# A change to a kernel

A Trainium2 kernel in raw Bass. Each change is traced through the code before it is run; then its result is given, and at the end why.

## The inputs

From the reference program:

~~~python
D_MODEL = 1024
BATCH = 1
SEQ = 512
DEPTH = 2
GRID_W = 64
CTX_LEN = 256
HEAD_DIM = 64
ATTN_HEADS = 8
KV_HEADS = 2
Q_PER_KV = ATTN_HEADS // KV_HEADS
ATTN_WIDTH = ATTN_HEADS * HEAD_DIM
KV_WIDTH = KV_HEADS * HEAD_DIM
WINDOW = 128
BLOCK = 128
FOURIER_GROUPS = 4
FOURIER_GROUP_DIM = 64
FOURIER_WIDTH = FOURIER_GROUPS * FOURIER_GROUP_DIM
CONV_GROUPS = 4
CONV_WIDTH = 256
CONV_TAPS = 3
MIX_WIDTH = ATTN_WIDTH + FOURIER_WIDTH + CONV_WIDTH
PROJ_SIZES = (ATTN_WIDTH, KV_WIDTH, KV_WIDTH, ATTN_WIDTH,
              FOURIER_WIDTH, FOURIER_WIDTH,
              CONV_WIDTH, CONV_WIDTH, CONV_WIDTH, CONV_WIDTH)
PROJ_WIDTH = 2 * ATTN_WIDTH + 2 * KV_WIDTH + 2 * FOURIER_WIDTH + 4 * CONV_WIDTH
ROPE_FREQS = HEAD_DIM // 4
ROPE_BASE = 10000.0
NORM_EPS = 1e-6
A_HEADS = 6
A_PAIRS = ((128, 1), (512, 4), (2048, 16))
B_HEADS = 4
B_QK_DIM = 32
B_V_DIM = 2 * B_QK_DIM
C_HEADS = 6
C_Q_LORA = 256
C_KV_LORA = 128
C_NOPE = 64
C_ROPE = 32
C_V = 64
ROPE_THETA = 10000.0
def setup_inputs(seed=0):
    out = dict(first_inputs(seed))
    for name, value in second_inputs(seed + 1).items():
        if name != "x":
            out[name + "_2"] = value
    return out
def setup_inputs(seed=0):
    import zlib
    import numpy as np
    out = dict(_drawn_inputs(seed))
    spreads = {}
    factors = {'b_mod': 2.918,
     'sink': 8.0,
     'conv_b': 8.0,
     'q_norm_g_2': 8.0,
     'kv_norm_g_2': 8.0,
     'diff_lambda_2': 7.142,
     'subln_g_2': 6.466}
    for name, (base, spread) in spreads.items():
        noise = np.random.default_rng([zlib.crc32(name.encode()), seed]).standard_normal(out[name].shape)
        drawn = base * np.exp(spread * noise) if base else spread * noise
        out[name] = __import__('jax').numpy.asarray(drawn.astype(out[name].dtype))
    for name, factor in factors.items():
        out[name] = (out[name] * factor).astype(out[name].dtype)
    return out
~~~

## The kernel

This version passes the check below. Parts that the changes do not touch are left out, as marked.

~~~python
from contextlib import ExitStack
import numpy as np
import concourse.bass as bass
from concourse import mybir
F32 = mybir.dt.float32
F32R = mybir.dt.float32r
ALU = mybir.AluOpType
ACT = mybir.ActivationFunctionType
AX_X = mybir.AxisListType.X
P = 128
D = 1024
KD = D // P
SEQ, CTX, DEPTH = 512, 256, 2
XT, CT = SEQ // P, CTX // P
TOK = SEQ + CTX
NT = XT + CT
HD = 64
# ... lines 18 to 20 left out
FC = FF // P
A_HEADS, B_HEADS, C_HEADS = 6, 4, 6
# ... lines 23 to 30 left out
ROPE = 32
QC = HD + ROPE
class Signal:
    def __init__(self, nc, ctx, seen, name):
        self.sem = ctx.enter_context(nc.semaphore(name))
        self.seen = seen.setdefault(name, {})
        self.count = 0
    def nth(self, key, by=1):
        self.count += by
        self.seen[key] = self.count
        return by
    def name_latest(self, key):
        self.seen[key] = self.count
    def at(self, key):
        return self.seen.get(key, 1)
    def after(self, key):
        return self.sem, self.at(key)
def _constants():
# ... lines 49 to 58 left out
    def rotation(n, half):
        r = np.zeros((n, n), f)
        for i in range(n):
            first = (i % (2 * half)) < half
# ... lines 63 to 67 left out
    c["cos2"] = np.ascontiguousarray(np.tile(np.cos(ang2).T, (P // 16, 1)).astype(f))
# ... lines 69 to 102 left out
def _program(nc, I, out, seen):
    ctx = ExitStack()
    with ctx:
        base = -(-nc.sbuf_base // 64) * 64
        names = {}
        def at(name, shape, off, dt=F32):
            n = 4 * int(np.prod(shape[1:]))
            assert base + off + n <= nc.sbuf_usable_end, (name, off, n)
            names[name] = (off, n)
            return nc.alloc_sbuf_tensor_at(name, shape, dt, offset=base + off)
# ... lines 113 to 121 left out
        ident = put("ident", [P, P])
# ... lines 123 to 135 left out
        small = put("small", [P, 3, 8])
# ... lines 137 to 179 left out
        assert 4 * (2 * 5 * P + KVH * TOK) <= 4 * 4 * TOK
# ... lines 181 to 185 left out
        assert names["ga"][0] + names["ga"][1] - mix_at >= 4 * NT * D
        assert names["cb"][0] + names["cb"][1] - names["gf"][0] >= 16 * D
        off = res_c_at
        g_hi = put("g_hi", [P, KD, SEQ], F32R)
# ... lines 190 to 196 stand in the diff
        ao = put("ao", [P, XT, D])
        tmp_c = at("tmp_c", [P, 2, SEQ], ao2_at)
        cq_hi = at("cq_hi", [P, 2, SEQ], ao2_at + 8 * SEQ, F32R)
# ... lines 200 to 203 left out
        qa = put("qa", [P, A_HEADS, SEQ])
        ka = put("ka", [P, 3, SEQ])
        va = put("va", [P, XT, 384])
        bq = put("bq", [P, 2 * B_HEADS, SEQ], F32R)
        bk = put("bk", [P, 2 * B_HEADS, SEQ], F32R)
        vb = put("vb", [P, XT, 256])
        strips = put("strips", [P, B_HEADS + A_HEADS - 1, SEQ])
        c_in = at("c_in", [P, XT, 416], names["strips"][0] + 4 * B_HEADS * SEQ)
        cos2 = put("cos2", [P, SEQ])
        sin2 = put("sin2", [P, SEQ])
        subln = put("subln", [P, HD])
        dlam = put("dlam", [P, 4 * 32])
        sums = put("sums", [P, 64])
        recips = put("recips", [P, 64])
# ... lines 218 to 223 stand in the diff
        off = ao2_at + 4 * 4 * SEQ
        hid_hi = put("hid_hi", [P, FC, SEQ], F32R)
        hid_lo = put("hid_lo", [P, FC, SEQ], F32R)
        tmp_f = at("tmp_f", [P, 4, SEQ], ao2_at)
        rr = at("rr", [A_HEADS + B_HEADS, SEQ + P], uf_at)
        hot = at("hot", [BUCKETS + 2, SEQ + P], uf_at + 4 * (SEQ + P))
        junk = at("junk", [P, D], uf_at)
        ps = ctx.enter_context(nc.psum_tensor("ps", [P, 8, 512], F32))
        ps_flat = ps[:].rearrange("p b n -> p (b n)")
        row = nc.dram_tensor("bias_row", [A_HEADS + B_HEADS, SEQ + P], F32).ap()
        scratch = nc.dram_tensor("bias_rows", [A_HEADS + B_HEADS, P * (SEQ + P)], F32).ap()
# ... lines 235 to 253 left out
        s_hi = Signal(nc, ctx, seen, "hi")
        s_hi_c = Signal(nc, ctx, seen, "hi_c")
        s_ht = Signal(nc, ctx, seen, "ht")
# ... lines 257 to 262 stand in the diff
        s_lat_t = Signal(nc, ctx, seen, "lat_t")
        s_latn = Signal(nc, ctx, seen, "latn")
        s_layer_consts = Signal(nc, ctx, seen, "layer_consts")
# ... lines 266 to 268 left out
        s_mixed = Signal(nc, ctx, seen, "mixed")
# ... lines 270 to 277 left out
        s_o_out = Signal(nc, ctx, seen, "o_out")
        s_ones = Signal(nc, ctx, seen, "ones")
        s_paired = Signal(nc, ctx, seen, "paired")
        s_probs = Signal(nc, ctx, seen, "probs")
        s_proj = Signal(nc, ctx, seen, "proj")
        s_padded = Signal(nc, ctx, seen, "padded")
        s_pt = Signal(nc, ctx, seen, "pt")
# ... lines 285 to 294 left out
        s_scored = Signal(nc, ctx, seen, "scored")
        s_scores = Signal(nc, ctx, seen, "scores")
# ... lines 297 to 306 left out
        s_tile_lo = Signal(nc, ctx, seen, "tile_lo")
        s_turned = Signal(nc, ctx, seen, "turned")
# ... lines 309 to 357 left out
        CHUNKS = (5, 6, 7, 0, 1, 2, 3, 4)
# ... lines 359 to 406 left out
        splits = [what for what, _, is_split in stream if is_split]
# ... lines 408 to 414 left out
        for n, (_, loads, _) in enumerate(stream):
# ... lines 416 to 431 left out
        VB = []
# ... lines 433 to 443 left out
        def units1(l):
            u = []
            for h in range(HEADS):
                b = HD * (h // 4)
                for i in range(XT + (CT if l < DEPTH - 1 else 0)):
                    ctx_v = [v1[:, XT + j, b:b + HD] for j in range(CT)]
                    if i < XT:
# ... lines 451 to 459 left out
                        vs = [v1[:, j, b:b + HD] for j in range(lo, hi + 1)] + ctx_v
                        mask = band_last[:] if i == XT - 1 else band_mid[:, P if i == 0 else 0:]
                    else:
                        keys, vs, mask = [(0, SEQ, CTX)], ctx_v, band_mid[:, 3 * P:]
# ... lines 464 to 468 left out
        def strip(head):
            if head < A_HEADS - 1:
                return strips[:, B_HEADS + head, :]
            if head == A_HEADS - 1:
                return strips_g[:, 1, :]
            return strips[:, head - A_HEADS, :]
        SLOT_ORDER = (3, 0, 2, 1)
        def units2():
            def unit(kind, h, i, q, k, v, mask, at_col):
                n = P * (i + 1)
                return dict(kind=kind, head=h, i=i, n=n, q=q[:, P * i:P * i + P], k=k[:, 0:n], vs=[v[:, j, HD * h:HD * h + HD] for j in range(i + 1)],
                            mask=mask[:, 384 - P * i:SEQ], col=at_col + HD * h, second=False, first=False)
            pairs, others = [], []
            for h in range(B_HEADS):
                for i in SLOT_ORDER:
                    two = [unit("b", h, i, bq[:, 2 * h + m, :], bk[:, 2 * h + m, :], vb, strip(A_HEADS + h), 384) for m in range(2)]
                    two[0]["first"], two[1]["second"] = True, True
                    pairs.append(two)
# ... lines 487 to 493 stand in the diff
                upto = (n + 1) * 40 // len(pairs[2:])
                half = (upto - done) // 2
# ... lines 496 to 551 stand in the diff
        def slots(y):
            return sc, pt, 1024, (2, 1, 1, 4)
        block = ctx.enter_context(nc.Block())
        @block.sync
        def _(sp):
            for dst, src in vectors[::2]:
                sp.dma_start(dst, src).then_inc(s_vectors.sem, 16)
            for n, (what, loads, _) in enumerate(stream):
                if n >= RAW:
                    sp.wait_ge(s_tile_lo.sem, s_tile_lo.at(stream[n - RAW][0]))
                    if stream[n - RAW][0] in shared:
                        sp.wait_ge(s_shared_lo.sem, s_shared_lo.at(stream[n - RAW][0]))
                if what == (0, "bc"):
                    sp.wait_ge(s_bias_row.sem, 16)
                    for h in range(A_HEADS + B_HEADS):
                        sp.dma_start(scratch[h].rearrange("(p n) -> p n", n=SEQ + P),
                                     row[h:h + 1, :].broadcast_to((P, SEQ + P))).then_inc(s_bias_rows.sem, 16)
# ... lines 569 to 572 left out
                    sp.dma_start(res_c[:], I["ctx"][0].rearrange("(t p) d -> p t d", p=P)).then_inc(s_x_landed.sem, 16)
# ... lines 574 to 589 left out
        def _(pool):
            pool.memset(ones[:], 1.0).then_inc(s_ones.sem, s_ones.nth(0))
            pool.memset(wf[:], 0.0).then_inc(s_wf_zero.sem, s_wf_zero.nth(0))
            for i, what in enumerate(splits):
                if what == (1, "q", 0):
                    for t in range(NT - 1):
                        x_ = res[:, t, :] if t < XT else res_c[:, t - XT, :]
                        pool.wait_ge(s_y_gated.sem, s_y_gated.at((0, t)))
                        pool.tensor_tensor(x_, x_, y1[:, t, :], ALU.add).then_inc(s_x_final.sem, s_x_final.nth((0, t)))
                if what[1] == "kv":
                    for k in range(KD):
# ... lines 601 to 606 stand in the diff
                    e = min(b, a + PIECE)
                    pool.tensor_tensor(w_lo[:, i % SPLIT, a:e], raw_of(what)[:, a:e], w_hi[:, i % SPLIT, a:e].bitcast(F32),
                                       ALU.subtract).then_inc(s_tile_lo.sem, s_tile_lo.nth(what))
        @block.scalar
        def _(act):
            todo = list(splits)
            def split_next(a=0, b=TILE):
# ... lines 614 to 617 left out
                if a == 0:
                    if i >= SPLIT:
                        act.wait_ge(s_mm.sem, s_mm.at(("tile", splits[i - SPLIT])))
                    wait_landed(act, what)
                act.activation(w_hi[:, i % SPLIT, a:b], raw_of(what)[:, a:b], ACT.Copy).then_inc(s_tile_hi.sem, s_tile_hi.nth(what))
# ... lines 623 to 630 left out
            def hi_rows(turned, y, what, t):
                for g in range(2):
                    act.wait_ge(turned.sem, turned.at((y, t, g)))
                    act.activation(g_hi[:, 4 * g:4 * g + 4, P * t:P * t + P], ps[:, bank_of(what, t) + g, :].rearrange("p (c n) -> p c n", c=4),
                                   ACT.Copy).then_inc(s_hi.sem, s_hi.nth((y, what, t, g)))
# ... lines 636 to 673 left out
            for l in range(DEPTH):
# ... lines 675 to 689 left out
                for k in range(KD):
                    act.wait_ge(s_mod_x.sem, s_mod_x.at((l, k)))
                    act.activation(tmp_x[:, k, :], ps[:, 4 + k % 2, 0:CTX], ACT.Identity, scale=mod_a[:, 1, k:k + 1],
                                   bias=mod[:, 1, k:k + 1]).then_inc(s_mod_c.sem, s_mod_c.nth((l, k)))
# ... lines 694 to 761 left out
                                             ACT.Copy).then_inc(s_four_out.sem, s_four_out.nth((l, i, "ctx")))
# ... lines 763 to 823 left out
            for l in range(DEPTH):
# ... lines 825 to 854 left out
                for what, dst, scale in (("bq", bq, -32 ** -0.5), ("bk", bk, 1.0)):
                    for c in range(2):
# ... lines 857 to 859 left out
                        for m in range(4):
                            for other in (0, 2 if what == "bq" else 1):
                                to = 32 * ((m + other) % 4)
                                act.activation(dst[to:to + 32, 4 * c + m, :], ps[32 * m:32 * m + 32, BB[what][c], :], ACT.Copy,
                                               scale=scale).then_inc(s_b_hi.sem, s_b_hi.nth((y, what, c, m, other > 0)))
# ... lines 865 to 868 left out
                def a_out(i):
                    act.wait_ge(s_mm.sem, s_mm.at((y, "a", i)))
                    if i < 3:
                        act.activation(qa[0:HD, 2 * i, :], ps[0:HD, AB[i], :], ACT.Copy, scale=-HD ** -0.5).then_inc(s_proj.sem, s_proj.nth((y, "a half", i)))
                        act.activation(qa[HD:P, 2 * i + 1, :], ps[HD:P, AB[i], :], ACT.Copy, scale=-HD ** -0.5).then_inc(s_proj.sem, s_proj.nth((y, "a", i)))
                    else:
                        act.activation(ka[:, i - 3, :], ps[:, AB[i], :], ACT.Copy).then_inc(s_proj.sem, s_proj.nth((y, "a", i)))
                for j in range(3):
                    if j == 2:
                        for i in range(3):
                            act.wait_ge(s_lat.sem, s_lat.at((y, i)))
                            act.activation(cq_hi[:, i, :] if i < 2 else ckv_hi[:], tmp_c[:, i % 2, :], ACT.Copy).then_inc(s_hi.sem, s_hi.nth((y, "c", i)))
# ... lines 881 to 884 left out
                for t in range(XT):
                    act.wait_ge(s_mm.sem, s_mm.at((y, "av", 1, t)))
                    act.activation(va[:, t, :], ps[:, 2 * t + 1, 0:384], ACT.Copy).then_inc(s_proj.sem, s_proj.nth((y, "av", 1, t)))
                act.activation(qr[HD:QC, 1, :], ps[HD:QC, 2, :], ACT.Copy).then_inc(s_proj.sem, s_proj.nth((y, "kr")))
                act.dma_start(strips_g[:, 0, :], I["causal"]).then_inc(s_causal.sem, s_causal.nth(y, 16))
                for g, n in ((0, P), (1, HD)):
                    act.wait_ge(s_mm.sem, s_mm.at((y, "qr", g)))
                    act.activation(qr[0:n, g, :], ps[0:n, 4 * g, :], ACT.Copy, scale=-QC ** -0.5).then_inc(s_proj.sem, s_proj.nth((y, "qr", g)))
                for h in range(A_HEADS):
                    load_strip(h, s_strips)
                for what, dst, scale in (("kn", kc, 1.0), ("qn", qc, -QC ** -0.5)):
                    for c in range(3):
                        act.wait_ge(s_mm.sem, s_mm.at((y, what, c)))
                        for g in range(2):
                            act.activation(dst[0:HD, 2 * c + g, :], ps[HD * g:HD * g + HD, CB[what][c], :], ACT.Copy, scale=scale).then_inc(s_proj.sem, s_proj.nth((y, what, c, g)))
# ... lines 900 to 920 stand in the diff
                    if step == 10:
                        split_next(TILE // 2, TILE)
                    if step == B_DONE + 4:
                        root((y, "sub"), 0, 16)
                    if step - 1 in turn_at:
# ... lines 926 to 937 stand in the diff
                split_next()
                for t in range(XT):
# ... lines 940 to 948 left out
                for j in range(FC):
# ... lines 950 to 952 left out
                    act.activation(hid_hi[:, j, :], tmp_f[:, 2 + j % 2, :], ACT.Copy).then_inc(s_hi.sem, s_hi.nth((y, "f", j)))
                    split_next()
                act.wait_ge(s_lo.sem, s_lo.at((y, "f", FC - 1)))
                act.wait_ge(s_hi.sem, s_hi.at((y, "f", FC - 1)))
# ... lines 957 to 972 left out
        def _(pe):
# ... lines 974 to 980 left out
            def left(what):
# ... lines 982 to 1006 left out
            def mod_fm(what):
                i = mod_at[what]
                l, _, j = what
# ... lines 1010 to 1025 left out
                        pe.wait_ge(s_q_lo.sem, s_q_lo.at((y, u["head"])))
# ... lines 1027 to 1072 left out
            for l in range(DEPTH):
# ... lines 1074 to 1203 left out
                        pe.wait_ge(s_four_out.sem, s_four_out.at((l, 1, c if part == 0 else "ctx")))
# ... lines 1205 to 1213 left out
                before = []
# ... lines 1215 to 1280 left out
            for l in range(DEPTH):
# ... lines 1282 to 1365 left out
                for g, n in ((0, P), (1, HD)):
                    up_q(4 * g, P * g, n, ("qr", g)).then_inc(s_mm.sem, s_mm.nth((y, "qr", g)))
                for c in range(3):
                    b = CB["kn"][c]
                    pe.wait_ge(*emptied[b])
                    emptied[b] = s_proj.after((y, "kn", c, 1))
                    mm3(ps[:, b, :], both_parts(ukv, lambda r: r[:, P * c:P * c + P]), both_parts(CKV, lambda r: r[:]),
                        True, True).then_inc(s_mm.sem, s_mm.nth((y, "kn", c)))
                for g, n in ((0, P), (1, QC)):
                    pe.wait_ge(*emptied[ROTB[g]])
                    emptied[ROTB[g]] = s_roped.after((y, g))
                    pe.wait_ge(s_proj.sem, s_proj.at((y, "qr", g)))
                    pe.matmul(ps[0:n, ROTB[g], :], rot[0:n, 0:n], qr[0:n, g, :], start=True, stop=True).then_inc(s_rot.sem, s_rot.nth((y, g)))
                for c in range(3):
                    up_q(CB["qn"][c], C_HEADS * ROPE + P * c, P, ("qn", c, 1)).then_inc(s_mm.sem, s_mm.nth((y, "qn", c)))
                for t in range(XT):
                    b = VCB[t]
                    pe.wait_ge(*emptied[b])
                    emptied[b] = s_proj.after((y, "vc", t))
# ... lines 1385 to 1452 stand in the diff
                        if kh == 0:
                            pe.wait_ge(*emptied[4 + t])
                            emptied[4 + t] = s_resid.after((y, 1, 0, t))
                        for k in range(4):
                            if t == 0:
                                pe.wait_ge(s_lo.sem, s_lo.at((y, "m", CHUNKS[4 * kh + k])))
                            m = mm3(ps[:, 4 + t, :], both_parts(G, lambda r: r[:, 4 * kh + k, P * t:P * t + P]),
# ... lines 1460 to 1466 stand in the diff
                    if len(ws) == kh:
                        ws.append(both_parts(begin((y, "o", 1, kh)), lambda r: r.rearrange("p (k c) -> p k c", k=4)))
                    if kh == 0:
# ... lines 1470 to 1475 left out
                    if t == XT - 1:
                        left((y, "o", 1, kh))
# ... lines 1478 to 1522 left out
                last = (FC // 2 - 2, FC // 2 - 1)
# ... lines 1524 to 1536 left out
        def _(dve):
            V = nc.vector
            def step(ins):
                ins.then_inc(s_dve_step.sem, s_dve_step.nth("latest"))
                dve.wait_ge(s_dve_step.sem, s_dve_step.count)
# ... lines 1542 to 1544 left out
            def lo_part(dst, src, hi, key, wait_key):
                dve.wait_ge(s_hi.sem, s_hi.at(wait_key))
                V.tensor_tensor(dst, src, hi.bitcast(F32), ALU.subtract).then_inc(s_lo.sem, s_lo.nth(key))
# ... lines 1548 to 1574 left out
                        V.tensor_tensor_reduce(s_[:, i % n_b, 0:n], ps_flat[:, o0:o0 + n], u["mask"], 1.0,
                                               u["sink"], ALU.add, ALU.min,
                                               small[:, 0, i % 8:i % 8 + 1]).then_inc(s_scored.sem, s_scored.nth((y, i)))
# ... lines 1578 to 1588 left out
            def mods_out(l, a, b, key):
                dve.wait_ge(s_mod.sem, s_mod.at((l, "mod", b // 2 - 1)))
                for s in range(2):
                    p_ = ps[:, 7, 256 + 64 * l + 2 * a:256 + 64 * l + 2 * b].rearrange("p (c s) -> p s c", s=2)[:, s, :]
# ... lines 1593 to 1622 left out
            for l in range(DEPTH):
# ... lines 1624 to 1668 left out
                cw, bias = VB[l]["conv_w"], VB[l]["conv_b"]
# ... lines 1670 to 1749 left out
            for l in range(DEPTH):
# ... lines 1751 to 1765 left out
                V.tensor_scalar(ssq[:, 4:8], ssq[:, 4:8], 1.0 / 128, EPS, ALU.mult, ALU.add).then_inc(s_var.sem, s_var.nth((y, "c")))
# ... lines 1767 to 1770 left out
                V.memset(qa[HD:P, 0::2, :], 0.0).then_inc(s_padded.sem, s_padded.nth(y))
                V.memset(qa[0:HD, 1::2, :], 0.0).then_inc(s_padded.sem, s_padded.nth(y))
                for what, dst, scale in (("bq", bq, -32 ** -0.5), ("bk", bk, 1.0)):
                    for c in range(2):
                        for m in range(4):
                            dve.wait_ge(s_b_hi.sem, s_b_hi.at((y, what, c, m, True)))
                            for other in (1, 3) if what == "bq" else (2, 3):
                                own, to = slice(32 * m, 32 * m + 32), 32 * ((m + other) % 4)
                                hi = dst[own, 4 * c + m, :].bitcast(F32)
                                V.scalar_tensor_tensor(dst[to:to + 32, 4 * c + m, :], ps[own, BB[what][c], :], scale, hi,
                                                       ALU.mult, ALU.subtract).then_inc(s_b_lo.sem, s_b_lo.nth((y, what, c)))
                for i in range(3):
# ... lines 1783 to 1785 left out
                    V.tensor_scalar(tmp_c[:, i % 2, :], ps[:, b, :], vec_t[:, gain:gain + 1], None, ALU.mult).then_inc(s_lat.sem, s_lat.nth((y, i)))
                    dve.wait_ge(s_lat.sem, s_lat.at((y, i)))
                    hi, lo = (cq_hi[:, i, :], cq_lo[:, i, :]) if i < 2 else (ckv_hi[:], ckv_lo[:])
                    lo_part(lo, tmp_c[:, i % 2, :], hi, (y, "c", i), (y, "c", i))
                dve.wait_ge(s_lo.sem, s_lo.at((y, "c", 2)))
                R = slice(HD, QC)
# ... lines 1792 to 1802 stand in the diff
                def sub_norm(st):
# ... lines 1804 to 1811 stand in the diff
                        V.tensor_scalar(ssq[:, 0:16], ssq[:, 0:16], 1.0 / HD, 1e-5, ALU.mult, ALU.add).then_inc(s_var.sem, s_var.nth((y, "sub")))
                    if st == B_DONE + 6:
                        inverse((y, "sub"), 0, 16)
                        step(V.tensor_scalar(rstd[:, 0:16], rstd[:, 0:16], lam_c[:, 1:2], None, ALU.mult))
                        r = rstd[:, 0:16].rearrange("p (t h) -> p t h", t=XT).unsqueeze(3).broadcast_to((P, XT, B_HEADS, HD))
                        step(V.tensor_tensor(o, o, r, ALU.mult))
# ... lines 1818 to 1863 stand in the diff
                    V.scalar_tensor_tensor(x_, x_, ALPHA, ps[:, bank, :], ALU.mult, ALU.add).then_inc(s_resid.sem, s_resid.nth((y, n, ch, t)))
                    dve.wait_ge(s_resid.sem, s_resid.at((y, n, ch, t)))
                    step(V.bn_stats(bn[:, t, ch, :], x_))
                def statistics(n, t):
                    step(V.bn_aggr(mean_var[:, t, :], bn[:, t, :, :].rearrange("p c s -> p (c s)")))
                    V.tensor_scalar(ssq[:, t:t + 1], mean_var[:, t, 1:2], LN_EPS, None, ALU.add).then_inc(s_var.sem, s_var.nth((y, n, t)))
                def norm(n, w, done, t):
# ... lines 1871 to 1873 left out
                    V.scalar_tensor_tensor(res[:, t, :], res[:, t, :], rstd[:, t:t + 1], w[:, 1, :], ALU.mult, ALU.add).then_inc(done.sem, done.nth((y, t)))
# ... lines 1875 to 1912 left out
    seen = {}
    for _ in range(2):
# ... lines 1915 to 1919 left out
~~~

## The check

Each version is built for the chip and then run in the instruction-level simulator with its race detector on. The run must end, and the outputs must be finite and agree with the reference within bounds. A version can fail by a data race, a semaphore race, a deadlock, NaN or inf, wrong values, a read of memory that it has not written, or a refusal by the build. The simulator fills memory that was never written with NaN and refuses most reads of bytes that still belong to an earlier tile.

## Change 1, to the kernel above

~~~diff
--- before.py
+++ after.py
@@ -190,7 +190,6 @@
         g_lo = put("g_lo", [P, KD, SEQ], F32R)
         qc = at("qc", [P, C_HEADS, SEQ], names["g_hi"][0])
         kc = at("kc", [P, C_HEADS, SEQ], names["g_lo"][0])
-        pt2 = at("pt2", [P, 2, SEQ], names["g_hi"][0] + 4 * C_HEADS * SEQ)
         qr = at("qr", [P, 2, SEQ], names["g_hi"][0] + 4 * C_HEADS * SEQ)
         strips_g = at("strips_g", [P, 2, SEQ], names["g_lo"][0] + 4 * C_HEADS * SEQ)
         ao2_at = off
@@ -218,6 +217,8 @@
         vc = at("vc", [P, XT, 384], names["w_lo"][0] + 4 * TILE * UP_SLOT)
         sc2 = [at(f"sc2_{i}", [P, SEQ], names["w_hi"][0] + 4 * (TILE * UP_SLOT + SEQ * i)) for i in range(4)]
         sc2.append(at("sc2_4", [P, SEQ], names["w_lo"][0] + 4 * (TILE * UP_SLOT + XT * 384)))
+        pt2 = [at(f"pt2_{i}", [P, SEQ], names["g_hi"][0] + 4 * (C_HEADS + i) * SEQ) for i in range(2)]
+        pt2.append(at("pt2_2", [P, SEQ], names["cos2"][0]))
         sq_b = at("sq_b", [P, 16, HD], names["bq"][0])
         ln1 = at("ln1", [P, 2, D], att_at)
         ln2 = at("ln2", [P, 2, D], ao2_at)
@@ -257,6 +258,7 @@
         s_k_hi = Signal(nc, ctx, seen, "k_hi")
         s_k_lo = Signal(nc, ctx, seen, "k_lo")
         s_kr_all = Signal(nc, ctx, seen, "kr_all")
+        s_kr_parts = Signal(nc, ctx, seen, "kr_parts")
         s_lam_exp = Signal(nc, ctx, seen, "lam_exp")
         s_lam_sums = Signal(nc, ctx, seen, "lam_sums")
         s_lat = Signal(nc, ctx, seen, "lat")
@@ -487,7 +489,7 @@
             for h in range(C_HEADS):
                 others += [unit("c", h, i, qc[0:QC, h, :], kc[0:QC, h, :], vc, strips_g[:, 0, :], 640) for i in SLOT_ORDER]
             for h in range(A_HEADS):
-                others += [unit("a", h, i, qa[:, h, :], ka[:, h // 2, :], va, strip(h), 0) for i in SLOT_ORDER]
+                others += [unit("a", h, i, qa[:, h, :], ka[:, h // 2, :], va, strip(h), 0) for i in (SLOT_ORDER if h < A_HEADS - 1 else (3, 2, 1, 0))]
             u = pairs[0] + pairs[1]
             done = 0
             for n, two in enumerate(pairs[2:]):
@@ -496,56 +498,49 @@
                 u += others[done:done + half] + two + others[done + half:upto]
                 done = upto
             u += others[done:]
-            rank, groups, lanes = 0, [], {False: [], True: []}
-            for x in u:
+            ranks, seen_heads = [], set()
+            for i, x in enumerate(u):
                 x["rank"] = None
-                if x["first"]:
-                    continue
-                x["rank"] = rank
-                rank += 1
-                what, lane = (x["kind"], x["head"]), lanes[x["kind"] == "b"]
-                ways = 1 if x["kind"] == "b" else 2
-                if what not in lane:
-                    groups.append(dict(what=what, n=len(groups), bank=7 if x["kind"] == "b" else 5 + len(lane) % 2, col=x["col"],
-                                       before=lane[-ways] if len(lane) >= ways else None, left=XT))
-                    lane.append(what)
-            by = {g["what"]: g for g in groups}
-            for i, x in enumerate(u):
-                x["group"] = by[(x["kind"], x["head"])]
                 if not x["first"]:
-                    x["opens"] = x["group"]["left"] == XT
-                    x["group"]["left"] -= 1
-                    x["group"]["last"], x["group"]["last_rank"] = i, x["rank"]
-                x["sum"] = 4 * x["group"]["n"] + x["i"]
-            return u, groups
-        N_SC, N_S, N_T, N_B = 5, 3, 2, 5
-        LATE = N_B + 1
-        _, GROUPS = units2()
-        evicted_at = {g["what"]: g["last"] + LATE for g in GROUPS}
-        LAST_STEP = max(evicted_at.values())
-        B_DONE = max(e for (kind, _), e in evicted_at.items() if kind == "b")
+                    x["rank"] = len(ranks)
+                    ranks.append(i)
+                    x["opens"] = (x["kind"], x["head"]) not in seen_heads
+                    seen_heads.add((x["kind"], x["head"]))
+                x["sum"] = 4 * (dict(a=0, b=A_HEADS, c=A_HEADS + B_HEADS)[x["kind"]] + x["head"]) + x["i"]
+            return u, ranks
+        N_S, N_T, N_B, N_P = 3, 5, 5, 3
+        S_BANKS, T_BANKS = (0, 4, 6), (2, 1, 3, 5, 7)
+        UNITS, RANKS = units2()
+        STEPS = len(UNITS) + N_B - 1
+        LAST = len(RANKS) - 1
+        def turns(step):
+            i = step - (N_B - 1)
+            return UNITS[i]["rank"] if 0 <= i < len(UNITS) else None
+        turn_step = {turns(step): step for step in range(STEPS)}
+        last_of = {}
+        for r, i in enumerate(RANKS):
+            last_of[UNITS[i]["kind"], UNITS[i]["head"]] = r
+        out_step = {what: turn_step[r + 3] if r + 3 <= LAST else STEPS for what, r in last_of.items()}
+        B_DONE = max(out_step["b", h] for h in range(B_HEADS))
         chunk_heads = {k: [("a", 2 * k), ("a", 2 * k + 1)] if k < 3 else [("b", 2 * (k - 3)), ("b", 2 * (k - 3) + 1)] if k < 5
                        else [("c", 2 * (k - 5)), ("c", 2 * (k - 5) + 1)] for k in range(KD)}
         turn_at = {}
         for k in (5, 6, 7, 0, 1, 2):
-            e = max(evicted_at[w] for w in chunk_heads[k])
-            if e + 2 <= LAST_STEP - LATE:
-                turn_at[e + 1] = k
-        IN_LOOP = list(turn_at.values())
-        REST = [k for k in (0, 1, 3, 4, 2) if k not in IN_LOOP]
+            e = max(out_step[w] for w in chunk_heads[k])
+            if e + 4 < STEPS:
+                turn_at[e + 2] = k
+        REST = [k for k in (0, 1, 3, 4, 2) if k not in turn_at.values()]
         AB = (4, 6, 1, 3, 4, 6)
         BB = {"bq": (1, 3), "bk": (5, 7)}
         CB = {"kn": (6, 1, 3), "qn": (0, 4, 6)}
-        VCB = (5, 7, 1, 3)
+        VCB = (2, 1, 3, 5)
         ROTB = (5, 7)
         TURNED = {}
-        units, _ = units2()
-        for step in range(LAST_STEP + 1):
-            i = step - (N_B - 1)
-            if 0 <= i < len(units) and units[i]["rank"] is not None:
-                TURNED["unit", units[i]["rank"]] = N_S + len(TURNED) % N_T
+        for step in range(STEPS):
+            if turns(step) is not None:
+                TURNED["unit", turns(step)] = T_BANKS[len(TURNED) % N_T]
             if step in turn_at:
-                TURNED["chunk", turn_at[step]] = N_S + len(TURNED) % N_T
+                TURNED["chunk", turn_at[step]] = T_BANKS[len(TURNED) % N_T]
         def bank_of(what, t):
             return 2 * t if what == "t" else 2 * (t % 2)
         MOD_STEP = (4, 6)
@@ -601,6 +596,15 @@
                         pool.wait_ge(s_hi_c.sem, s_hi_c.at((what[0], k)))
                         pool.tensor_tensor(h_lo[:, k, SEQ:], tmp_x[:, k, :], h_hi[:, k, SEQ:].bitcast(F32),
                                            ALU.subtract).then_inc(s_lo_c.sem, s_lo_c.nth((what[0], k)))
+                if what[1:] == ("o", 0, 0):
+                    R = slice(HD, QC)
+                    pool.wait_ge(s_kr_parts.sem, s_kr_parts.at(what[0]))
+                    pool.wait_ge(s_tile_lo.sem, s_tile_lo.at(splits[i - 1]))
+                    pool.tensor_tensor(kc[R, 0, :], qr[R, 1, :], tmp_c[R, 1, :], ALU.add).then_inc(s_kr_all.sem, s_kr_all.nth((what[0], 0)))
+                    pool.wait_ge(s_kr_all.sem, s_kr_all.at((what[0], 0)))
+                    for h in range(1, C_HEADS):
+                        pool.tensor_copy(kc[R, h, :], kc[R, 0, :]).then_inc(s_kr_all.sem, s_kr_all.nth((what[0], h)))
+                    pool.wait_ge(s_kr_all.sem, s_kr_all.at((what[0], C_HEADS - 1)))
                 pool.wait_ge(s_tile_hi.sem, s_tile_hi.at(what))
                 b = POOL_COLS if what in shared else TILE
                 for a in range(0, b, PIECE):
@@ -900,21 +904,20 @@
                 act.wait_ge(s_mm.sem, s_mm.at((y, "vc", XT - 1)))
                 for t in range(XT):
                     act.activation(vc[:, t, :], ps[:, VCB[t], 0:384], ACT.Copy).then_inc(s_proj.sem, s_proj.nth((y, "vc", t)))
-                units, groups = units2()
-                for step in range(len(units) + N_B - 1):
-                    i = step - (N_B - 1)
-                    if i >= 0 and units[i]["rank"] is not None:
-                        r, n = units[i]["rank"], units[i]["n"]
+                for step in range(STEPS):
+                    r = turns(step)
+                    if r is not None:
+                        n = UNITS[RANKS[r]]["n"]
                         act.wait_ge(s_turned.sem, s_turned.at((y, r)))
-                        if r >= 2:
-                            act.wait_ge(s_mixed.sem, s_mixed.at((y, r - 2)))
-                        act.activation(pt2[:, r % 2, 0:n], ps[:, TURNED["unit", r], 0:n], ACT.Copy).then_inc(s_pt.sem, s_pt.nth((y, r)))
-                    if step < len(units):
-                        u = units[step]
-                        n = u["n"]
+                        if r >= N_P:
+                            act.wait_ge(s_mixed.sem, s_mixed.at((y, r - N_P)))
+                        act.activation(pt2[r % N_P][:, 0:n], ps[:, TURNED["unit", r], 0:n], ACT.Copy).then_inc(s_pt.sem, s_pt.nth((y, r)))
+                    if step < len(UNITS):
+                        u = UNITS[step]
+                        n, p_ = u["n"], sc2[step % N_B]
                         total = small[:, 1, step % 8:step % 8 + 1] if u["second"] else sums[:, u["sum"]:u["sum"] + 1]
                         act.wait_ge(s_scored.sem, s_scored.at((y, step)))
-                        act.activation(sc2[step % N_SC][:, 0:n], sc2[step % N_SC][:, 0:n], ACT.Exp, bias=small[:, 0, step % 8:step % 8 + 1], scale=-1.0,
+                        act.activation(p_[:, 0:n], p_[:, 0:n], ACT.Exp, bias=small[:, 0, step % 8:step % 8 + 1], scale=-1.0,
                                        accum_out=total).then_inc(s_probs.sem, s_probs.nth((y, step)))
                     if step == 8:
                         split_next(0, TILE // 2)
@@ -926,12 +929,12 @@
                         k = turn_at[step - 1]
                         act.wait_ge(s_aot.sem, s_aot.at((y, k)))
                         act.activation(g_hi[:, CHUNKS.index(k), :], ps[:, TURNED["chunk", k], :], ACT.Copy).then_inc(s_hi.sem, s_hi.nth((y, "m", k)))
-                act.wait_ge(s_mixed.sem, s_mixed.at((y, units[-1]["rank"])))
+                act.wait_ge(s_mixed.sem, s_mixed.at((y, LAST)))
                 for i, w in enumerate(("ln1_g_2", "ln1_b_2")):
                     act.dma_start(ln1[:, i, :], I[w][l].partition_broadcast(P)).then_inc(s_ln.sem, s_ln.nth((y, 1), 16))
                 for n, k in enumerate(REST):
                     act.wait_ge(s_aot.sem, s_aot.at((y, k)))
-                    act.activation(g_hi[:, CHUNKS.index(k), :], ps[:, n % N_S, :], ACT.Copy).then_inc(s_hi.sem, s_hi.nth((y, "m", k)))
+                    act.activation(g_hi[:, CHUNKS.index(k), :], ps[:, n % 4, :], ACT.Copy).then_inc(s_hi.sem, s_hi.nth((y, "m", k)))
                     if n == 1:
                         split_next()
                 split_next()
@@ -1385,68 +1388,57 @@
                     mm3(ps[:, b, 0:C_HEADS * HD], both_parts(CKV, lambda r: r[:, P * t:P * t + P]),
                         both_parts(ukv, lambda r: r[:, C_HEADS * HD:2 * C_HEADS * HD]), True, True).then_inc(s_mm.sem, s_mm.nth((y, "vc", t)))
                 left((y, "up"))
-                units, groups = units2()
                 def turn_chunk(k, b):
                     pe.wait_ge(*emptied[b])
                     emptied[b] = s_lo.after((y, "m", k))
                     if 3 <= k < 5:
                         pe.wait_ge(s_sub.sem, s_sub.at(y))
                     else:
-                        for what in chunk_heads[k]:
-                            pe.wait_ge(s_o_out.sem, s_o_out.at((y, what)))
+                        pe.wait_ge(s_o_out.sem, s_o_out.at((y, max(last_of[w] for w in chunk_heads[k]))))
                     for t in range(XT):
                         m = pe.transpose(ps[:, b, P * t:P * t + P], ao[:, t, P * k:P * k + P], ident[:])
                     m.then_inc(s_aot.sem, s_aot.nth((y, k)))
+                def mix(r):
+                    u, b = UNITS[RANKS[r]], TURNED["unit", r]
+                    pe.wait_ge(s_pt.sem, s_pt.at((y, r)))
+                    if u["kind"] == "c":
+                        pe.wait_ge(s_proj.sem, s_proj.at((y, "vc", XT - 1)))
+                    for j, v in enumerate(u["vs"]):
+                        m = pe.matmul(ps[:, b, 0:HD], pt2[r % N_P][:, P * j:P * j + P], v, start=j == 0, stop=j == len(u["vs"]) - 1)
+                    m.then_inc(s_mixed.sem, s_mixed.nth((y, r)))
                 pe.wait_ge(s_b_lo.sem, s_b_lo.at((y, "bk", 1)))
-                for b in range(KD):
-                    pe.wait_ge(*emptied[b])
-                for step in range(len(units) + N_B):
-                    if step < len(units):
-                        u = units[step]
-                        if step >= N_S:
-                            pe.wait_ge(s_scored.sem, s_scored.at((y, step - N_S)))
+                for step in range(STEPS):
+                    if step < len(UNITS):
+                        u, b = UNITS[step], S_BANKS[step % N_S]
+                        pe.wait_ge(*emptied[b])
+                        emptied[b] = s_scored.after((y, step))
                         if u["kind"] == "c":
                             pe.wait_ge(s_roped.sem, s_roped.at((y, 1)))
-                            pe.wait_ge(s_kr_all.sem, s_kr_all.at(y))
+                            pe.wait_ge(s_kr_all.sem, s_kr_all.at((y, u["head"])))
                             pe.wait_ge(s_proj.sem, s_proj.at((y, "qn", 2, 1)))
                         if u["kind"] == "a":
                             pe.wait_ge(s_padded.sem, s_padded.at(y))
-                        pe.matmul(ps[:, step % N_S, 0:u["n"]], u["q"], u["k"], start=True, stop=True).then_inc(s_scores.sem, s_scores.nth((y, step)))
-                    i = step - (N_B - 1)
-                    if 0 <= i < len(units) and units[i]["rank"] is not None:
-                        u = units[i]
-                        r = u["rank"]
-                        if u["second"]:
+                        pe.matmul(ps[:, b, 0:u["n"]], u["q"], u["k"], start=True, stop=True).then_inc(s_scores.sem, s_scores.nth((y, step)))
+                    r = turns(step)
+                    if r is not None:
+                        i, b = RANKS[r], TURNED["unit", r]
+                        if UNITS[i]["second"]:
                             pe.wait_ge(s_paired.sem, s_paired.at((y, i)))
                         else:
                             pe.wait_ge(s_probs.sem, s_probs.at((y, i)))
-                        b = TURNED["unit", r]
                         pe.wait_ge(*emptied[b])
-                        emptied[b] = s_pt.after((y, r))
-                        for j in range(len(u["vs"])):
-                            m = pe.transpose(ps[:, b, P * j:P * j + P], sc2[i % N_SC][:, P * j:P * j + P], ident[:])
+                        emptied[b] = s_o_out.after((y, r))
+                        for j in range(len(UNITS[i]["vs"])):
+                            m = pe.transpose(ps[:, b, P * j:P * j + P], sc2[i % N_B][:, P * j:P * j + P], ident[:])
                         m.then_inc(s_turned.sem, s_turned.nth((y, r)))
-                    i = step - N_B
-                    if i >= 0 and units[i]["rank"] is not None:
-                        u = units[i]
-                        n, r, g = len(u["vs"]), u["rank"], u["group"]
-                        pe.wait_ge(s_pt.sem, s_pt.at((y, r)))
-                        if u["opens"] and g["before"]:
-                            pe.wait_ge(s_o_out.sem, s_o_out.at((y, g["before"])))
-                        if u["kind"] == "c" and u["opens"]:
-                            pe.wait_ge(s_proj.sem, s_proj.at((y, "vc", XT - 1)))
-                        o = ps[:, g["bank"], HD * u["i"]:HD * u["i"] + HD]
-                        for j, v in enumerate(u["vs"]):
-                            m = pe.matmul(o, pt2[:, r % 2, P * j:P * j + P], v, start=j == 0, stop=j == n - 1)
-                        m.then_inc(s_mixed.sem, s_mixed.nth((y, r)))
+                        if r >= 2:
+                            mix(r - 2)
                     if step in turn_at:
                         turn_chunk(turn_at[step], TURNED["chunk", turn_at[step]])
-                for b in range(N_S):
-                    emptied[b] = s_scored.after((y, len(units) - 1))
-                for g in groups:
-                    emptied[g["bank"]] = s_o_out.after((y, g["what"]))
+                mix(LAST - 1)
+                mix(LAST)
                 for n, k in enumerate(REST[:-1]):
-                    turn_chunk(k, n % N_S)
+                    turn_chunk(k, n % 4)
                 for kh in (0, 1):
                     w = both_parts(begin((y, "o", 0, kh)), lambda r: r.rearrange("p (k c) -> p k c", k=4))
                     for t in range(XT):
@@ -1460,7 +1452,7 @@
                                     both_parts(w, lambda r: r[:, k, :]), kh == 0 and k == 0, kh == 1 and k == 3)
                         m.then_inc(s_mm.sem, s_mm.nth((y, "o", 0, t) if kh else (y, "o part", 0, t)))
                         if kh == 0 and t == 0:
-                            turn_chunk(REST[-1], (len(REST) - 1) % N_S)
+                            turn_chunk(REST[-1], (len(REST) - 1) % 4)
                     left((y, "o", 0, kh))
                 ws = []
                 for t, kh in staggered(XT):
@@ -1792,11 +1784,8 @@
                 for g, n in ((0, P), (1, QC)):
                     dve.wait_ge(s_rot.sem, s_rot.at((y, g)))
                     step(V.tensor_tensor(tmp_c[0:n, g, :], ps[0:n, ROTB[g], :], sin2[0:n, :], ALU.mult))
-                    step(V.tensor_tensor(qr[0:n, g, :], qr[0:n, g, :], cos2[0:n, :], ALU.mult))
-                    if g == 1:
-                        step(V.tensor_tensor(kc[R, 0, :], qr[R, 1, :], tmp_c[R, 1, :], ALU.add))
-                        for h in range(1, C_HEADS):
-                            V.tensor_copy(kc[R, h, :], kc[R, 0, :]).then_inc(s_kr_all.sem, s_kr_all.nth(y))
+                    V.tensor_tensor(qr[0:n, g, :], qr[0:n, g, :], cos2[0:n, :], ALU.mult).then_inc(s_kr_parts.sem, s_kr_parts.nth(y))
+                    dve.wait_ge(s_kr_parts.sem, s_kr_parts.count)
                     for h in range(4 * g, 4 if g == 0 else C_HEADS):
                         own = slice(32 * (h % 4), 32 * (h % 4) + 32)
                         V.tensor_tensor(qc[R, h, :], qr[own, g, :], tmp_c[own, g, :], ALU.add).then_inc(s_roped.sem, s_roped.nth((y, g)))
@@ -1804,8 +1793,7 @@
                     o = ao[:, :, 384:640].rearrange("p t (h d) -> p t h d", d=HD)
                     sq = sq_b[:].rearrange("p (t h) d -> p t h d", t=XT)
                     if st == B_DONE + 1:
-                        for h in range(B_HEADS):
-                            dve.wait_ge(s_o_out.sem, s_o_out.at((y, ("b", h))))
+                        dve.wait_ge(s_o_out.sem, s_o_out.at((y, max(last_of["b", h] for h in range(B_HEADS)))))
                         step(V.tensor_tensor(sq, o, o, ALU.mult))
                     if st == B_DONE + 2:
                         step(V.tensor_reduce(ssq[:, 0:16], sq_b[:], AX_X, ALU.add))
@@ -1818,46 +1806,53 @@
                     if st == B_DONE + 7:
                         g = subln[:].unsqueeze(1).unsqueeze(1).broadcast_to((P, XT, B_HEADS, HD))
                         V.tensor_tensor(o, o, g, ALU.mult).then_inc(s_sub.sem, s_sub.nth(y))
-                units, groups = units2()
+                def rows_out2(r):
+                    u = UNITS[RANKS[r]]
+                    if u["kind"] == "b":
+                        step(V.reciprocal(recips[:, u["sum"]:u["sum"] + 1], sums[:, u["sum"]:u["sum"] + 1]))
+                    elif u["opens"]:
+                        a = u["sum"] - u["i"]
+                        dve.wait_ge(s_probs.sem, s_probs.at((y, RANKS[last_of[u["kind"], u["head"]]])))
+                        step(V.reciprocal(recips[:, a:a + XT], sums[:, a:a + XT]))
+                    dve.wait_ge(s_mixed.sem, s_mixed.at((y, r)))
+                    V.tensor_scalar(ao[:, u["i"], u["col"]:u["col"] + HD], ps[:, TURNED["unit", r], 0:HD], recips[:, u["sum"]:u["sum"] + 1], None,
+                                    ALU.mult).then_inc(s_o_out.sem, s_o_out.nth((y, r)))
                 dve.wait_ge(s_strips_b.sem, s_strips_b.at(y))
-                for st in range(max(LAST_STEP, B_DONE + 7) + 1):
-                    if st < len(units):
-                        u = units[st]
+                for st in range(STEPS):
+                    if st < len(UNITS):
+                        u = UNITS[st]
                         n = u["n"]
-                        if st >= N_SC and units[st - N_SC]["first"]:
-                            dve.wait_ge(s_paired.sem, s_paired.at((y, st - N_SC + 1)))
-                        elif st >= N_SC:
-                            dve.wait_ge(s_turned.sem, s_turned.at((y, units[st - N_SC]["rank"])))
+                        if st >= N_B and UNITS[st - N_B]["first"]:
+                            dve.wait_ge(s_paired.sem, s_paired.at((y, st - N_B + 1)))
+                        elif st >= N_B:
+                            dve.wait_ge(s_turned.sem, s_turned.at((y, UNITS[st - N_B]["rank"])))
                         if u["kind"] == "c":
                             dve.wait_ge(s_causal.sem, s_causal.at(y))
                         if u["kind"] == "a":
                             dve.wait_ge(s_strips.sem, s_strips.at(y))
                         dve.wait_ge(s_scores.sem, s_scores.at((y, st)))
-                        V.tensor_tensor_reduce(sc2[st % N_SC][:, 0:n], ps[:, st % N_S, 0:n], u["mask"], 1.0, 3.0e38, ALU.add, ALU.min,
+                        V.tensor_tensor_reduce(sc2[st % N_B][:, 0:n], ps[:, S_BANKS[st % N_S], 0:n], u["mask"], 1.0, 3.0e38, ALU.add, ALU.min,
                                                small[:, 0, st % 8:st % 8 + 1]).then_inc(s_scored.sem, s_scored.nth((y, st)))
                     i = st - 2
-                    if 0 <= i < len(units) and units[i]["second"]:
-                        u = units[i]
+                    if 0 <= i < len(UNITS) and UNITS[i]["second"]:
+                        u = UNITS[i]
                         n, ratio = u["n"], small[:, 2, i % 8:i % 8 + 1]
                         dve.wait_ge(s_probs.sem, s_probs.at((y, i)))
                         step(V.reciprocal(ratio, small[:, 1, i % 8:i % 8 + 1]))
                         step(V.tensor_scalar(ratio, ratio, sums[:, u["sum"]:u["sum"] + 1], lam[:, 4:5], ALU.mult, ALU.mult))
-                        V.scalar_tensor_tensor(sc2[i % N_SC][:, 0:n], sc2[i % N_SC][:, 0:n], ratio, sc2[(i - 1) % N_SC][:, 0:n],
+                        V.scalar_tensor_tensor(sc2[i % N_B][:, 0:n], sc2[i % N_B][:, 0:n], ratio, sc2[(i - 1) % N_B][:, 0:n],
                                                ALU.mult, ALU.add).then_inc(s_paired.sem, s_paired.nth((y, i)))
-                    for g in groups:
-                        if evicted_at[g["what"]] == st:
-                            a = 4 * g["n"]
-                            dve.wait_ge(s_probs.sem, s_probs.at((y, g["last"])))
-                            step(V.reciprocal(recips[:, a:a + XT], sums[:, a:a + XT]))
-                            dve.wait_ge(s_mixed.sem, s_mixed.at((y, g["last_rank"])))
-                            V.tensor_tensor(ao[:, :, g["col"]:g["col"] + HD], ps[:, g["bank"], 0:XT * HD].rearrange("p (t d) -> p t d", t=XT),
-                                            recips[:, a:a + XT].unsqueeze(2).broadcast_to((P, XT, HD)), ALU.mult).then_inc(s_o_out.sem, s_o_out.nth((y, g["what"])))
+                    if turns(st) is not None and turns(st) >= 3:
+                        rows_out2(turns(st) - 3)
                     sub_norm(st)
-                    if st - 1 in turn_at:
-                        k = turn_at[st - 1]
+                    if st - 2 in turn_at:
+                        k = turn_at[st - 2]
                         lo_part(g_lo[:, CHUNKS.index(k), :], ps[:, TURNED["chunk", k], :], g_hi[:, CHUNKS.index(k), :], (y, "m", k), (y, "m", k))
+                assert B_DONE + 7 < STEPS
+                for r in range(LAST - 2, LAST + 1):
+                    rows_out2(r)
                 for n, k in enumerate(REST):
-                    lo_part(g_lo[:, CHUNKS.index(k), :], ps[:, n % N_S, :], g_hi[:, CHUNKS.index(k), :], (y, "m", k), (y, "m", k))
+                    lo_part(g_lo[:, CHUNKS.index(k), :], ps[:, n % 4, :], g_hi[:, CHUNKS.index(k), :], (y, "m", k), (y, "m", k))
                 def residual(n, ch, t, key, bank):
                     dve.wait_ge(s_mm.sem, s_mm.at(key))
                     x_ = res[:, t, 512 * ch:512 * ch + 512]
~~~

### Trace

1. Hunks in order.
- `pt2` becomes three tiles: the two `qr` slots, and `cos2`.
- New semaphore `s_kr_parts`.
- The last `a` head uses slot order (3,2,1,0).
- `units2` loses its groups. `sum` is now 4*head index + i. Score banks are (0,4,6), turn banks (2,1,3,5,7). `VCB` becomes (2,1,3,5).
- Pool takes over the key-rope add and the five `kc` copies, before tile `("o",0,0)`.
- ACT copies into `pt2[r % 3]`.
- PE transposes rank r, then mixes rank r-2 into that rank's own turn bank.
- DVE drops its `kc` work. `rows_out2` evicts each rank. Leftover chunks use banks `n % 4`.

2. Unit order. There are 16 pairs, and `others` has 48 entries. Indices 0-3 are pairs. After them o0@4, pair 5-6, o1@7, o2@8, pair 9-10, o3@11, o4@12, o5@13, pair 14-15, o6@16, o7@17, o8@18, pair 19-20, o9@21, o10@22, o11@23, pair 24-25, o12@26, o13@27, o14@28. The 14 later pairs end with o37@67, pair 68-69, o38@70, o39@71, and the total is 80. STEPS = 84.

3. Does `assert B_DONE + 7 < STEPS` hold? The last b rank is index 69. Three ranks later is index 72, turned at step 76, so B_DONE = 76 and 83 < 84. It holds, and `sub_norm` reaches its last stage at st 83.

4. Can the turn banks deadlock? Rank r is transposed, copied by ACT, mixed at turn r+2 and evicted by DVE at turn r+3. Its bank returns five entries later, or at turn r+4 with one chunk between. PE waits `emptied[b] = s_o_out.after((y, r))`, and DVE has already passed that turn. ACT at rank r waits `s_mixed` of r-3, which PE issues at turn r-1. No cycle.

5. Is the bank shared unsafely by transpose and mix? `mix` waits `s_pt.at((y, r))`, so ACT has read the whole transpose first. DVE waits `s_mixed.at((y, r))`. The matmul starts with `start=j == 0`. Closed.

6. Entry to the loop: banks 0, 4 and 6 were emptied by projection signals, 2/1/3/5 by `vc`, and 7 by `s_roped`. Each first use waits `emptied[b]`. For `VCB[0] = 2` the earlier setting of `emptied[2]` is left out, so no finding rests on it.

7. Does `rows_out2` wait for a probability that comes too late? For the head opened at 4, the last unit is 11. Its first eviction is at the turn of index 8, step 12, and unit 11 is already scored. A sparse head opens at 38, its last unit is 45, and the turn of index 42 is step 46. Scoring of 45 precedes it. For b, `sums` was complete when DVE formed the pair. The 64 `sum` columns fit.

8. Chunks. c heads 0,1 end at index 17. Three ranks on (18, 20, 21) gives index 21, so `out_step` = 25 and `turn_at[27] = 5`. The a heads 2,3 end at 71, giving 78; 82 < 84, so `turn_at[80] = 1`. DVE handles it at st 82, inside the loop. REST = [3,4,2], on banks 0, 1 and 2.

9. `pt2[2]` on `cos2`: DVE's last read of `cos2` is followed by `dve.wait_ge(s_kr_parts.sem, ...)`, before any scoring on DVE, so ACT's write at rank 2 follows it. Whether and when layer 1 reloads `cos2` is in omitted lines, so nothing is claimed.

10. `pt2[1]` is `qr` slot 1, now read by Pool in `kc[R, 0, :] = qr + tmp_c`. ACT writes it at step 7. PE at step 4 scored o0, a c unit, after `s_kr_all.at((y, 0))`, the add's own increment. PE's transpose at step 7 follows and signals ACT. Closed.

11. Are Pool's inputs ready? `s_kr_parts.at(y)` names the second increment, and `tmp_c` slot 1 was completed by `step` before it. Both inputs start at partition 64, all in SBUF, which Pool may access. The copies wait for the add. Pool needs nothing from the score loop, so no cycle is visible. Whether an earlier-phase tile also has `what[1:] == ("o", 0, 0)` is not shown.

12. Who protects `kc[R, 0, :]` while Pool copies it to heads 1 to 5? `kc` head 0 is `g_lo` slot 0. `CHUNKS.index(5)` is 0, so the lo part of chunk 5 writes `g_lo[:, 0, :]` on all partitions, including 64-95. Formerly DVE did both the copies and this write. Now they are on different engines.

13. The order behind that write: DVE at st 29 waits `s_hi((y,"m",5))`, ACT waits `s_aot`, and PE signals it in step 27. PE's newest Pool wait by then is for o13, head 3: `s_kr_all.at((y, 3))`. DVE's own `s_scores` waits at st 28 and 29 cover o14 (again head 3) and a b unit. So copies 1, 2 and 3 are ordered. Copies 4 and 5, which still read `kc[R, 0, :]`, are not. PE first waits for head 4 at o16, index 32.

14. Does another path cover them? Pool's `pool.wait_ge(s_kr_all.sem, s_kr_all.at((what[0], C_HEADS - 1)))` orders Pool's later tile work only. PE consumes `("o",0,0)` after the loop. ACT's split at step 8 waits on `s_mm` of an old tile and on landed data; its second half at step 10 adds no wait. A landing would imply Pool's o tile only if RAW were tiny, and lines 614-617 are left out. No printed wait puts copies 4 and 5 before st 29. The Trainium skill says engines run independently and synchronise only through semaphores. In time Pool would normally finish far earlier, but that is no ordering.

15. Correct order for destinations: copies to heads 1 to 3 are waited by their own scores before slots 1 and 2 are overwritten by chunks 6 and 7. Only the common source is exposed.

16. Weighing: build, banks and progress look sound, and the values would likely be right on ordinary timing. The unordered pair, Pool's read of `kc[R, 0, :]` for heads 4 and 5 against DVE's write of `g_lo[:, 0, :]`, is what a race detector is expected to report. The doubt is an unseen ordering in omitted lines. Forecast: a data race.

Verdict before the run: it fails with a data race (chance of passing: 37 in 100).

### Result

The version failed with a data race.

~~~text
RaceCondition: Single-core race (core 0)
WRITE(g_lo_111) without proper synchronization with prior op READ(kc_113) which is Pool instruction #298, but this WRITE is only synchronized with Pool instructions through #296.
Prior Instruction I-977 :  PL TensorCopy out=[dt.float32@kc_113_set+199168:[[3072, 32], [1, 512]]] in=[dt.float32@kc_113_set+196608:[[3072, 32], [1, 512]]]  update:S[kr_all]++1
Current Instruction I-17660 : DVE TensorTensor wait:S[hi]>=46 out=[dt.float32r@g_lo_111_set:[[4096, 128], [1, 512]]] in=[dt.float32@ps_set+2560:[[4096, 128], [1, 512]], dt.float32@g_hi_110_set:[[4096, 128], [1, 512]]] op=AluOpType.subtract  update:S[lo]++1
~~~

## Trying a fix

Step 13 found it. Pool's I-977 (#298) is the copy to `kc` head 5: destination minus source is 2560, or 5 × 512. DVE's I-17660 writes `g_lo` slot 0, knowing Pool only through #296, head 3. DVE must wait for the last copy's `s_kr_all` increment.

~~~diff
--- before.py
+++ after.py
@@ -1848,4 +1848,5 @@
                     if st - 2 in turn_at:
                         k = turn_at[st - 2]
+                        dve.wait_ge(s_kr_all.sem, s_kr_all.at((y, C_HEADS - 1)))
                         lo_part(g_lo[:, CHUNKS.index(k), :], ps[:, TURNED["chunk", k], :], g_hi[:, CHUNKS.index(k), :], (y, "m", k), (y, "m", k))
                 assert B_DONE + 7 < STEPS
~~~

The wait puts all five copies before the first write of `g_lo` in the loop; later writes inherit it. It adds no cycle: PE already needed Pool's add for o0, and Pool issues the copies after that add without waiting for score-loop work. The remaining risk is a second fault behind the first, above all `pt2[2]` on `cos2` across layers, whose reload stands in left-out lines. Passing is likelier than not. Chance of passing: 77 in 100.

The patched version passed the check.

The run confirms that the added DVE wait closes the reported race and that no further fault shows in the simulator; the patched version was not run on a chip. It is a cure: the ordering is real. It only holds DVE's first in-loop `lo_part` of each layer until the last copy is done; at that layer's later chunks the wait is already met. PE could instead wait for the last copy before turning chunk 5. The forecast's worry over a `cos2` reload rested on left-out lines, as it said.

## Why change 1 failed

The deciding rule is that of the Trainium skill's architecture overview: engines run in parallel and are ordered only by semaphores, and unsynchronised access to the same memory is a real hazard. Before the change DVE issued both the copies and this write, and PE waited before every `c` unit for the last copy.

On a chip heads 4 and 5 could receive chunk data if Pool ran late. That was not run.

The trace in hindsight. Steps 12 and 13 decided it, and both hold on a recount. Step 14 rested on left-out lines 614-617 and on an unprinted `RAW`; the message settles its doubt, for nothing orders the last copy before the write. The doubt in step 6 over `emptied[2]`, that in step 9 over a `cos2` reload and that in step 11 over an earlier-phase tile were left open; the patched version keeps those lines and passed the check in the simulator. No second fault showed.

To carry over. When copies move from the engine that later overwrites their source to another engine, find the newest of those copies that the overwriting engine has waited for, directly or through another engine's signal. Per-head waits cover only the heads already consumed, while every copy reads the shared source.
